# A change to a kernel

A Trainium2 kernel in Tile. Each change is traced through the code before it is run; then its result is given, and at the end why.

## The inputs

From the reference program:

~~~python
D_MODEL = 1024
BATCH = 1
SEQ = 1024
DEPTH = 2
GRID_W = 64
CTX_LEN = 256
EPS = 1e-6
N_MOD = 6
RET_HEADS = 4
RET_DK = 128
RET_DV = 128
RET_CHUNK = 128
ROPE_BASE = 10000.0
FNET_GROUPS = 4
FNET_CH = 128
DN_HEADS = 4
DN_DK = 128
DN_DV = 128
DN_CHUNK = 64
DN_CONV = 3
SGU_GROUPS = 4
SGU_CH = 128
SGU_CHUNK = 128
MOE_GROUPS = 4
MOE_EXP_PER_GROUP = 8
MOE_EXPERTS = MOE_GROUPS * MOE_EXP_PER_GROUP
MOE_TOP_K = 2
MOE_HIDDEN = 512
MOE_BLOCK = 128
RET_QK = RET_HEADS * RET_DK
RET_V = RET_HEADS * RET_DV
FNET_W = FNET_GROUPS * FNET_CH
E_K = RET_QK
E_V = 2 * RET_QK
E_G = 2 * RET_QK + RET_V
E_F = 2 * RET_QK + 2 * RET_V
EVEN_IN = E_F + FNET_W
EVEN_MIX = RET_V + FNET_W
DN_QK = DN_HEADS * DN_DK
DN_V = DN_HEADS * DN_DV
SGU_W = SGU_GROUPS * SGU_CH
O_K = DN_QK
O_V = 2 * DN_QK
O_Z = 2 * DN_QK + DN_V
O_A = O_Z + DN_V
O_U = O_A + 4 * DN_HEADS
O_S = O_U + SGU_W
ODD_IN = O_S + SGU_W
ODD_MIX = DN_V + SGU_W
kernel_name = 'hybrid_prefix_diffusion_block'
F32 = jnp.float32
~~~

## The kernel

This version passes the check below. Parts that the changes do not touch are left out, as marked.

~~~python
import math
from contextlib import ExitStack
import numpy as np
import concourse.bass as bass
import concourse.tile as tile
from concourse import mybir
F32 = mybir.dt.float32
F32R = mybir.dt.float32r
BF16 = mybir.dt.bfloat16
F16 = mybir.dt.float16
I32 = mybir.dt.int32
AF = mybir.ActivationFunctionType
OP = mybir.AluOpType
AX = mybir.AxisListType
PSUM = bass.MemoryType.PSUM
DRAM = bass.MemoryType.DRAM
P = 128
D = 1024
KD = D // P
NCTX = 256
NLAT = 1024
NTOK = NCTX + NLAT
EPS = 1e-6
BLKS = [(0, 256), (256, 512), (768, 512)]
def host_consts():
# ... lines 26 to 31 left out
    cs, sn = np.cos(ang).T.astype(np.float32), np.sin(ang).T.astype(np.float32)
# ... lines 33 to 53 left out
    for l in range(7):
        b = 1 << l
        blk = (i[:, None] // (2 * b)) == (i[None, :] // (2 * b))
        odd = (i // b) % 2 == 1
        low = blk & odd[:, None] & ~odd[None, :]
        if l == 0:
            mk += [(np.eye(128) - low) / 4096, (np.eye(128) - low.T) / 4096]
        else:
            mk += [(np.eye(128) - low)[:, ~odd] / 4096, (np.eye(128) - low.T)[:, odd] / 4096]
    c["lvl"] = np.concatenate(mk, 1).astype(np.float32)
    c["far"] = np.concatenate([np.where(i[:, None] <= i[None, :], 0.0, -1e30), np.where(i[:, None] >= i[None, :], 0.0, -1e30)], 1).astype(np.float32)
    c["desc"] = np.tile((8.0 - np.arange(8))[None], (128, 1)).astype(np.float32)
    c["iota"] = np.tile(np.arange(128)[None], (128, 1)).astype(np.float32)
# ... lines 67 to 72 stand in the diff
        self.dbg = dbg or {}
    def copy_act(self, out, in_, scale=1.0):
        self.nc.scalar.activation(out, in_, AF.Copy, scale=scale)
    def rsqrt(self, pool, x, n, name, scale=1.0, eps=EPS):
        v = self.nc.vector
        xe = pool.tile([P, n], F32, name=name + "_x", tag=name + "_x")
        xh = pool.tile([P, n], F32, name=name + "_h", tag=name + "_h")
        y = pool.tile([P, n], F32, name=name + "_y", tag=name + "_y")
        s = pool.tile([P, n], F32, name=name + "_s", tag=name + "_s")
        si = pool.tile([P, n], I32, name=name + "_i", tag=name + "_i")
        v.tensor_scalar(out=xe, in0=x, scalar1=scale, scalar2=eps, op0=OP.mult, op1=OP.add)
# ... lines 84 to 86 left out
        for _ in range(3):
# ... lines 88 to 91 left out
    def split(self, pool, raw, shape, name, scale=None):
        hi = pool.tile(shape, F32R, name=name + "h", tag=name + "h")
        lo = pool.tile(shape, F32R, name=name + "l", tag=name + "l")
        if scale is None:
            self.nc.scalar.activation(hi, raw, AF.Copy)
            self.nc.vector.tensor_tensor(out=lo, in0=raw, in1=hi.bitcast(F32), op=OP.subtract)
        else:
            self.nc.scalar.activation(hi, raw, AF.Copy, scale=scale)
            self.nc.vector.scalar_tensor_tensor(out=lo, in0=raw, scalar=scale, in1=hi.bitcast(F32), op0=OP.mult, op1=OP.subtract)
# ... lines 101 to 103 left out
        m(ps, lhsT=lh, rhs=rh, start=start, stop=False)
        m(ps, lhsT=lh, rhs=rl, start=False, stop=False)
        m(ps, lhsT=ll, rhs=rh, start=False, stop=stop)
    def run(self, upto=99):
        tc, nc = self.tc, self.nc
        with ExitStack() as st:
            self.cst = st.enter_context(tc.tile_pool(name="cst", bufs=1))
            self.dr = st.enter_context(tc.tile_pool(name="dr", bufs=1, space=DRAM))
            self.rt = st.enter_context(tc.tile_pool(name="rt", bufs=1))
            self.consts()
            self.ada_setup()
            self.xs = [self.t["ctx"][0, 0:128], self.t["ctx"][0, 128:256]] + [self.t["x"][0, i * 128:(i + 1) * 128] for i in range(8)]
            self.rawn = 2112
            with tc.tile_pool(name="raw", bufs=4, reuse_waits="tile") as self.raw:
                self.layer0_a()
                if upto <= 1:
                    return
                self.layer0_b()
                if upto <= 2:
                    self.nc.sync.dma_start(self.dbg["x1"], self.x1_d)
                    self.nc.sync.dma_start(self.dbg["h2"], self.h2_d)
                    self.nc.sync.dma_start(self.dbg["lgt"], self.lgt)
                    return
                self.layer1_pre()
                self.route(0, 0)
                self.moe(0, 0, self.layer1_ws)
            self.layer1_a()
            self.xs = [self.x2_d[i * P:(i + 1) * P, :] for i in range(10)]
            self.rawn = 2048
            with tc.tile_pool(name="rawb", bufs=4, reuse_waits="tile") as self.raw:
                self.layer1_b()
                self.route(1, 2)
                self.moe(1, 2)
            self.final()
    def consts(self):
# ... lines 139 to 141 left out
        self.id16 = self.cst.tile([P, P], F16, name="id16")
# ... lines 143 to 146 left out
        self.idm = self.cst.tile([P, P], F16, name="idm")
        nc.vector.tensor_scalar(out=self.idm, in0=self.ident, scalar1=-4096.0, scalar2=None, op0=OP.mult)
    def ada_setup(self):
# ... lines 150 to 156 left out
        self.mods = [self.dr.tile([2, 6144], F32, name=f"mod{i}") for i in range(2)]
# ... lines 158 to 161 left out
    def ada_steps(self, layer, blk, pool, ps):
        nc, t = self.nc, self.t
        box = {}
        def step(k):
            w = self.raw.tile([P, self.rawn], F32, name="raw", tag="raw")[:, 0:2048]
            nc.sync.dma_start(w, t["ada_w"][layer, k * P:(k + 1) * P, blk * 2048:(blk + 1) * 2048])
            if k == 0:
# ... lines 169 to 171 left out
                for j in range(4):
                    nc.tensor.matmul(acc[32 * j:32 * j + 32, :], lhsT=self.ident[0:4, j:j + 1].to_broadcast([4, 32]), rhs=b,
# ... lines 174 to 182 left out
            if blk == 0:
# ... lines 184 to 187 left out
                S, A = self.Sc[:, layer], self.Ac[:, layer]
                for i in range(2):
                    nc.vector.tensor_copy(S[:, i].rearrange("p (j q) -> p q j", q=4), tv[:, :, 0:2, i])
                    nc.vector.scalar_tensor_tensor(out=A[:, i].rearrange("p (j q) -> p q j", q=4), in0=tv[:, :, 2:4, i], scalar=1.0,
# ... lines 192 to 197 left out
    def bcast(self, pool, src, name, bufs=None):
        r = pool.tile([P, D], F32, name=name, tag=name, bufs=bufs)
        self.nc.sync.dma_start(r, src.to_broadcast([P, D]))
# ... lines 201 to 210 left out
    def transpose_in(self, ps, x, xt):
        nc = self.nc
        for half in range(2):
# ... lines 214 to 216 left out
            nc.scalar.activation(xt[:, half * 4:half * 4 + 4, :], tp, AF.Copy)
    def norm_T(self, wk, ps, x):
# ... lines 219 to 222 left out
        r = self.rsqrt(wk, ss, 1, "nr", scale=1.0 / D)
# ... lines 224 to 227 left out
    def modulate(self, layer, i, hT, xt):
# ... lines 229 to 235 left out
        nc.scalar.activation(hi, xt, AF.Copy)
        nc.vector.tensor_tensor(out=lo, in0=xt, in1=hi.bitcast(F32), op=OP.subtract)
    def hT_pool(self, st, name):
        hp = st.enter_context(self.tc.tile_pool(name=name, bufs=1, reuse_waits="tile"))
        return [tuple(hp.tile([P, KD, n], F32R, name=f"{name}{x}{b}") for x in "hl") for b, (t0, n) in enumerate(BLKS)]
    def wpiece(self, pool, W, c0, n=2):
# ... lines 242 to 244 left out
        for m in range(n):
            yield self.split(pool, raw[:, :, m * P:(m + 1) * P], [P, KD, P], "w")
    def layer0_a(self):
        tc, nc, t = self.tc, self.nc, self.t
        dr = self.dr
        self.qT_d = dr.tile([512, NTOK], F32, name="qT_d")
        self.kT_d = dr.tile([512, NTOK], F32, name="kT_d")
        self.v_d = dr.tile([NTOK, 512], F32, name="v_d")
        self.gT_d = dr.tile([512, NTOK], F32, name="gT_d")
        self.yT_d = dr.tile([512, NTOK], F32, name="yT_d")
        W = t["even_w_in"][0]
        pool = lambda s, **k: s.enter_context(tc.tile_pool(reuse_waits="tile", **k))
        with ExitStack() as st:
            hT = self.hT_pool(st, "hT")
            wsp = pool(st, name="w", bufs=3)
            sg = pool(st, name="sg", bufs=2)
            ps = pool(st, name="ips", bufs=1, space=PSUM)
            bg = []
            with ExitStack() as s2:
# ... lines 264 to 271 left out
                def wv_half(h):
# ... lines 273 to 275 left out
                    nc.scalar.activation(wvh[:, :, c], raw, AF.Copy)
                    nc.vector.tensor_tensor(out=wvl[:, :, c], in0=raw, in1=wvh[:, :, c].bitcast(F32), op=OP.subtract)
                xt = {}
                for i, f in enumerate(self.ada_steps(0, 0, sg, ps)):
# ... lines 280 to 284 left out
                self.modulate(0, 0, hT, xt.pop(0))
                wv_half(1)
                xt[2] = self.norm_T(wk, ps, xload(2))
                self.modulate(0, 1, hT, xt.pop(1))
                for blk in ((0, 1), (0, 2), (1, 0), (1, 1), (1, 2)):
                    bg += self.ada_steps(*blk, sg, ps)
                for i in range(10):
                    if i + 3 < 10:
                        xt[i + 3] = self.norm_T(wk, ps, xload(i + 3))
                    if i + 2 < 10:
                        self.modulate(0, i + 2, hT, xt.pop(i + 2))
# ... lines 296 to 300 left out
                    e = sg.tile([P, 512], F32, name="e", tag="e")
                    nc.scalar.activation(e, acc, AF.Copy)
                    nc.gpsimd.dma_start(self.v_d[i * P:(i + 1) * P, :], e)
                    if i >= 5:
                        bg.pop(0)()
            self.inproj0(st, hT, W, wsp, sg, ps, bg, pool)
    def inproj0(self, st, hT, W, wsp, sg, ps, bg, pool):
        tc, nc, t = self.tc, self.nc, self.t
        rp = pool(st, name="rp", bufs=1)
        fst = ExitStack()
# ... lines 311 to 320 left out
        seq = [(w, ch) for w in "fgkq" for ch in range(4)]
        for g in range(4):
            ch_todo.setdefault(g + 1, []).append(lambda g=g: ch_todo.setdefault(g + 2, []).insert(0, self.fnet(g, ft[g], fp, ps, chcs, tok, tokc)))
        pieces = None
        ret = None
        for s, (what, ch) in enumerate(seq):
            if what == "k" and ch == 0:
                fst.close()
# ... lines 329 to 331 left out
            if what == "q" and ch == 0:
                ret = self.ret_begin(ps)
            if ch % 2 == 0:
                pieces = self.wpiece(wsp, W, cols[what] + ch * P)
            wh, wl = next(pieces)
            if what == "f":
                ft[ch] = fp.tile([P, NTOK], F32, name="ft", tag="ft")
            for b, (t0, n) in enumerate(BLKS):
# ... lines 340 to 342 left out
                if what == "f":
                    nc.scalar.activation(ft[ch][:, t0:t0 + n], acc[:, 0:n], AF.Copy)
                else:
                    self.evac0(what, ch, b, t0, n, acc, sg, rope)
                if bg and (b or s % 2):
                    bg.pop(0)()
                if ret:
                    ret.pop(0)()
            for f in ch_todo.pop(s, []):
                f()
        for f in bg + ret:
            f()
    def evac0(self, what, ch, b, t0, n, acc, sg, rope):
        nc = self.nc
        e = sg.tile([P, 512], F32, name="e", tag="e")
        dst = {"q": self.qT_d, "k": self.kT_d, "g": self.gT_d}[what]
        if what in "qk" and b > 0:
            l0 = t0 - NCTX
            a = sg.tile([P, 512], F32, name="ra", tag="ra", bufs=1)
# ... lines 362 to 365 left out
        else:
            nc.scalar.activation(e[:, 0:n], acc[:, 0:n], AF.Silu if what == "g" else AF.Copy)
        nc.gpsimd.dma_start(dst[ch * P:(ch + 1) * P, t0:t0 + n], e[:, 0:n])
    def fnet(self, g, ft, fp, ps, chcs, tok, tokc):
# ... lines 370 to 375 left out
        for c2 in range(5):
# ... lines 377 to 379 left out
            nc.scalar.activation(ac if c2 == 0 else X[:, 2 * c2 - 2:2 * c2, :], p, AF.Copy)
        tt(out=gc[:, 0, :], in0=ac[:, 0, :], in1=ac[:, 1, :], op=OP.add)
        tt(out=gc[:, 1, :], in0=ac[:, 0, :], in1=ac[:, 1, :], op=OP.subtract)
        Y = fp.tile([P, 8, 256], F32, name="fx", tag="fx")
        A, S = OP.add, OP.subtract
        c = float(np.sqrt(np.float64(0.5)))
        re, im = slice(0, 128), slice(128, 256)
        tt(out=Y[:, 0:4], in0=X[:, 0:4], in1=X[:, 4:8], op=A)
        tt(out=Y[:, 4:8], in0=X[:, 0:4], in1=X[:, 4:8], op=S)
        Z = fp.tile([P, 8, 256], F32, name="fx", tag="fx")
        tt(out=Z[:, 0:2], in0=Y[:, 0:2], in1=Y[:, 2:4], op=A)
        tt(out=Z[:, 2:4], in0=Y[:, 0:2], in1=Y[:, 2:4], op=S)
        tt(out=Z[:, 4, re], in0=Y[:, 4, re], in1=Y[:, 6, im], op=A)
        tt(out=Z[:, 4, im], in0=Y[:, 4, im], in1=Y[:, 6, re], op=S)
        tt(out=Z[:, 6, re], in0=Y[:, 4, re], in1=Y[:, 6, im], op=S)
        tt(out=Z[:, 6, im], in0=Y[:, 4, im], in1=Y[:, 6, re], op=A)
        M = ac
        tt(out=M[:, 0], in0=Y[:, 5], in1=Y[:, 7], op=S)
        tt(out=M[:, 1], in0=Y[:, 5], in1=Y[:, 7], op=A)
        tt(out=Z[:, 5, re], in0=M[:, 0, re], in1=M[:, 1, im], op=A)
        tt(out=Z[:, 5, im], in0=M[:, 0, im], in1=M[:, 1, re], op=S)
        tt(out=Z[:, 7, re], in0=M[:, 1, re], in1=M[:, 0, im], op=A)
        tt(out=Z[:, 7, im], in0=M[:, 1, im], in1=M[:, 0, re], op=S)
        G = fp.tile([P, 8, 256], F32, name="fx", tag="fx")
        tt(out=G[:, 0], in0=Z[:, 0], in1=Z[:, 1], op=A)
        tt(out=G[:, 4], in0=Z[:, 0], in1=Z[:, 1], op=S)
        tt(out=G[:, 2, re], in0=Z[:, 2, re], in1=Z[:, 3, im], op=A)
        tt(out=G[:, 2, im], in0=Z[:, 2, im], in1=Z[:, 3, re], op=S)
        tt(out=G[:, 6, re], in0=Z[:, 2, re], in1=Z[:, 3, im], op=S)
        tt(out=G[:, 6, im], in0=Z[:, 2, im], in1=Z[:, 3, re], op=A)
        stt = v.scalar_tensor_tensor
        stt(out=G[:, 1], in0=Z[:, 5], scalar=c, in1=Z[:, 4], op0=OP.mult, op1=A)
        stt(out=G[:, 5], in0=Z[:, 5], scalar=-c, in1=Z[:, 4], op0=OP.mult, op1=A)
        stt(out=G[:, 3, re], in0=Z[:, 7, im], scalar=c, in1=Z[:, 6, re], op0=OP.mult, op1=A)
        stt(out=G[:, 3, im], in0=Z[:, 7, re], scalar=-c, in1=Z[:, 6, im], op0=OP.mult, op1=A)
        stt(out=G[:, 7, re], in0=Z[:, 7, im], scalar=-c, in1=Z[:, 6, re], op0=OP.mult, op1=A)
        stt(out=G[:, 7, im], in0=Z[:, 7, re], scalar=c, in1=Z[:, 6, im], op0=OP.mult, op1=A)
        def tokens():
            yT = fp.tile([P, 8, 256], F32, name="fx", tag="fx").rearrange("p a b -> p (a b)")[:, 0:NTOK]
            for q in range(3):
                n = 2 if q == 2 else 4
                p = ps.tile([P, 4, P], F32, name="fdf", tag="tp", bufs=2)
                for j in range(n):
                    src, tab, k1 = (gc, tokc, j) if q == 2 else (G, tok, 4 * q + j)
                    nc.tensor.matmul(p[:, j, :], lhsT=src[:, k1, re], rhs=tab[:, k1, 0, :], start=True, stop=False)
                    nc.tensor.matmul(p[:, j, :], lhsT=src[:, k1, im], rhs=tab[:, k1, 1, :], start=False, stop=True)
# ... lines 426 to 429 left out
                nc.scalar.activation(o, p[:, 0:n, :], AF.Copy)
            nc.gpsimd.dma_start(self.yT_d[g * P:(g + 1) * P, :], yT)
        return tokens
    def decay_tables(self, pool, tmp):
# ... lines 434 to 436 left out
        nc.sync.dma_start(lg, t["ret_decay_logit"].rearrange("a d h -> a (d h)").to_broadcast([P, 8]))
        nc.scalar.activation(lg, lg, AF.Exp, scale=-1.0)
# ... lines 439 to 449 left out
        nc.scalar.activation(self.gch, lg, AF.Exp, scale=128.0)
        E = tmp.tile([P, 2, 4, P], F32, name="dtab2")
# ... lines 452 to 461 left out
    def ret_begin(self, ps):
# ... lines 463 to 468 left out
        with tc.tile_pool(name="dtp", bufs=1, side="right", reuse_waits="tile") as tmp:
            self.decay_tables(b0, tmp)
        order = [1, 0] + list(range(9, 1, -1))
        st = [None]
# ... lines 473 to 598 left out
    def mix_split(self, wk, a, b):
# ... lines 600 to 602 left out
        for j, src in ((4, b), (0, a)):
            nc.scalar.activation(mh[:, j:j + 4], src, AF.Copy)
            nc.vector.tensor_tensor(out=ml[:, j:j + 4], in0=src, in1=mh[:, j:j + 4].bitcast(F32), op=OP.subtract)
        return mh, ml
    def outproj(self, layer, wk, ps, n, mh, ml, wo):
# ... lines 608 to 620 left out
        for nh in range(2):
            op = ps.tile([P, 512], F32, name="op", tag="op", bufs=2)
            for i, k in enumerate((4, 5, 6, 7, 0, 1, 2, 3)):
# ... lines 624 to 632 left out
        r = self.rsqrt(wk, ss, 1, "n2", scale=1.0 / D)
# ... lines 634 to 638 left out
    def router(self, wk, ps, n, h2):
        nc = self.nc
        hT = wk.tile([P, KD, P], F32, name="h2T", tag="h2T", bufs=1)
        for half in range(2):
# ... lines 643 to 645 left out
            nc.scalar.activation(hT[:, half * 4:half * 4 + 4], tp, AF.Copy)
# ... lines 647 to 650 left out
    def chunk_T(self, pool, src, n, tag, bufs=None):
        r = pool.tile([P, 4, P], F32, name=tag, tag=tag, bufs=bufs)
        self.nc.sync.dma_start(r, src.rearrange("(h p) t -> p h t", p=P)[:, :, n * P:(n + 1) * P])
        return r
    def flat(self, pool, src, tag, bufs=None):
        r = pool.tile([P, 4, P], F32, name=tag, tag=tag, bufs=bufs)
        self.nc.sync.dma_start(r.rearrange("p h c -> p (h c)"), src)
        return r
    def route(self, layer, t0):
# ... lines 660 to 662 left out
        NT = 10 - t0
# ... lines 664 to 674 left out
        with ExitStack() as st:
            w = st.enter_context(tc.tile_pool(name="rw", bufs=1))
            ps = st.enter_context(tc.tile_pool(name="rps", bufs=1, space=PSUM))
# ... lines 678 to 690 left out
            def bc(a, *sh):
                return a.to_broadcast([P, *sh])
# ... lines 693 to 702 left out
            d, sg = sm(NT, 4), sm(NT)
            tt(out=d, in0=lg, in1=bc(gm[:, :, None], NT, 4), op=OP.subtract)
            nc.scalar.activation(d, d, AF.Exp)
            red(out=sg, in_=d, op=OP.add, axis=AX.X)
            v.reciprocal(sg, sg)
# ... lines 708 to 715 left out
            tt(out=e2, in0=m2, in1=m1, op=OP.subtract)
# ... lines 717 to 719 left out
            tt(out=w1, in0=w1, in1=sg, op=OP.mult)
# ... lines 721 to 723 left out
            for k, o in ((0, o1), (1, o2)):
                f = sm(NT, 4, 8)
                tt(out=f, in0=bc(og[:, :, :, None], NT, 4, 8), in1=bc(o[:, :, None, :], NT, 4, 8), op=OP.mult)
                oh.append(f.rearrange("p n g e -> p n (g e)"))
# ... lines 728 to 750 left out
            with tc.tile_pool(name="rw2", bufs=4) as w2:
# ... lines 752 to 757 left out
            lf = sm(32)
            v.tensor_copy(lf, ls[:, 0])
            self.slot_index(w, lf, self.sidx, self.gidx, 32)
            nb, ni = sm(32), sm(32, dt=I32)
            ts(out=nb, in0=rk[:, NT], scalar1=127.0, scalar2=None, op0=OP.add)
            v.tensor_copy(ni, nb)
            ts(out=ni, in0=ni, scalar1=7, scalar2=None, op0=OP.arith_shift_right)
            v.tensor_copy(nb, ni)
            ts(out=nb, in0=nb, scalar1=-1.0, scalar2=0.0, op0=OP.add, op1=OP.max)
            cu = [sm(32), sm(32)]
            v.tensor_copy(cu[0], nb)
# ... lines 769 to 778 left out
            tt(out=g2, in0=ge, in1=bc(nb[:, None, :], 20, 32), op=OP.mult)
            red(out=bj, in_=g2, op=OP.add, axis=AX.X)
            tt(out=bj, in0=self.iota[:, 0:20], in1=bj, op=OP.subtract)
# ... lines 782 to 787 left out
    def slot_index(self, w, lf, sidx, gidx, n):
        v = self.nc.vector
        e = w.tile([P, n], F32, name="sl_e", tag="sl_e")
        v.tensor_scalar(out=e, in0=lf, scalar1=0.0, scalar2=1048577.0, op0=OP.is_equal, op1=OP.mult)
        v.scalar_tensor_tensor(out=e, in0=lf, scalar=-1.0, in1=e, op0=OP.add, op1=OP.add)
        v.tensor_copy(sidx, e)
        v.tensor_scalar(out=gidx, in0=sidx, scalar1=1, scalar2=None, op0=OP.arith_shift_right)
    def moe(self, layer, t0, tail=None):
        tc, nc, t = self.tc, self.nc, self.t
        v = nc.vector
        NT = 10 - t0
# ... lines 799 to 801 left out
        self.y2_d = self.dr.tile([2 * NR, D], F32, name=f"y2_d{layer}")
        with ExitStack() as st:
            pool = lambda **k: st.enter_context(tc.tile_pool(reuse_waits="tile", **k))
# ... lines 805 to 811 left out
            for i in range(NX):
                xe.append(xp.tile([P, D], F32, name=f"xe{i}"))
                nc.gpsimd.memset(xe[i], 0.0)
            nw = [0]
            def load(src, w=None):
                if w is None:
# ... lines 818 to 820 left out
                nc.sync.dma_start(w, src.rearrange("o (k p) c -> p (o k) c", p=P))
# ... lines 822 to 831 left out
            def parts(w, after=None):
                for k in range(0, 4, 2):
# ... lines 834 to 836 left out
                    for j in range(2):
                        yield k + j, hi[:, j], lo[:, j]
            def rows_T(x):
                xh = wk.tile([P, KD, P], F32R, name="xTh", tag="xTh")
                xl = wk.tile([P, KD, P], F32R, name="xTl", tag="xTl")
                for h in range(2):
# ... lines 843 to 845 left out
                    nc.scalar.activation(xh[:, h * 4:h * 4 + 4], tp, AF.Copy)
                    v.tensor_tensor(out=xl[:, h * 4:h * 4 + 4], in0=tp, in1=xh[:, h * 4:h * 4 + 4].bitcast(F32), op=OP.subtract)
                return xh, xl
            def gate_up(xT, w, after=[None] * 6):
                acc = []
                for i, nm in enumerate("gu"):
# ... lines 852 to 856 left out
                    acc.append(a)
# ... lines 858 to 868 left out
            def down(aT, w, gate, after=[None] * 6):
                y = wk.tile([P, D], F32, name="ye", tag="ye")
                for h in range(2):
# ... lines 872 to 874 left out
                    nc.scalar.activation(y[:, h * 512:(h + 1) * 512], acc, AF.Copy, scale=gate)
# ... lines 876 to 894 left out
    def moe_rest(self, NT, wk, xp, ps, xe, load, halves, gather, scatter, rows_T, gate_up, act, act_T, down):
# ... lines 896 to 898 left out
        lf = xp.tile([P, 2], F32, name="lfo")
# ... lines 900 to 905 left out
        def slots():
            v.scalar_tensor_tensor(out=sel, in0=self.iota[:, 0:20], scalar=jc, in1=self.ovb, op0=OP.is_equal, op1=OP.mult)
            v.tensor_reduce(out=eb, in_=sel, op=OP.add, axis=AX.X)
            v.tensor_scalar(out=kk, in0=self.key, scalar1=eb, scalar2=None, op0=OP.subtract)
# ... lines 910 to 915 left out
            v.tensor_copy(lf, ls)
            self.slot_index(wk, lf[:, 0:1], si, gi, 1)
# ... lines 918 to 923 left out
        with tc.For_i(0, nov, 1) as j:
# ... lines 925 to 927 left out
            v.tensor_copy(gc, lf[:, 1:2])
# ... lines 929 to 933 left out
    def layer1_pre(self):
        self.wst = ExitStack()
        self.wring = self.wst.enter_context(self.tc.tile_pool(name="wring", bufs=4, side="right", reuse_waits="tile"))
    def layer1_ws(self):
# ... lines 938 to 940 left out
        for cols in ([(2576, 264)], [(2840, 248), (2048, 16)]):
# ... lines 942 to 948 left out
            nc.scalar.activation(hi, raw, AF.Copy)
            nc.vector.tensor_tensor(out=lo, in0=raw, in1=hi.bitcast(F32), op=OP.subtract)
            self.ws.append([w.rearrange("p (k c) -> p k c", k=KD) for w in (hi, lo)])
    def layer1_a(self):
        tc, nc, t = self.tc, self.nc, self.t
        v = nc.vector
        dr = self.dr
        self.x2_d = dr.tile([NTOK, D], F32, name="x2_d")
        self.kT_d = dr.tile([512, NTOK], F32, name="kT1_d")
        self.qT_d = dr.tile([512, NTOK], F32, name="qT1_d")
        self.zT_d = dr.tile([512, NTOK], F32, name="zT1_d")
        self.uT_d = dr.tile([512, NTOK], F32, name="uT1_d")
        self.s_d = dr.tile([NTOK, 512], F32, name="s1_d")
        self.gsT_d = dr.tile([512, NTOK], F32, name="gsT1_d")
        self.v_d = dr.tile([NTOK, 512], F32, name="v1_d")
# ... lines 964 to 970 stand in the diff
        with ExitStack() as st:
            hT = self.hT_pool(st, "hU")
            raw = pool(st, name="raw1", bufs=2)
            cp = pool(st, name="cp1", bufs=1)
            sg = pool(st, name="sg1", bufs=2)
            ps = pool(st, name="ips1", bufs=1, space=PSUM)
            self.abt = cp.tile([P, 10, 16], F32, name="abt")
            with ExitStack() as s2:
                wk = pool(s2, name="nx1", bufs=2)
                G2 = None
                for i in range(10):
# ... lines 982 to 984 left out
                    self.inproj_s(sg, ps, i, hT)
            self.inproj1(st, hT, raw, cp, sg, ps, pool)
        self.wst.close()
    def combine(self, wk, ps, i, G2):
# ... lines 989 to 1002 left out
        r = self.rsqrt(wk, ss, 1, "nr", scale=1.0 / D)
        nc.scalar.activation(y[:, 1], x, AF.Copy, scale=r)
# ... lines 1005 to 1007 left out
    def inproj_s(self, sg, ps, i, hT):
# ... lines 1009 to 1011 left out
        if i == 1:
# ... lines 1013 to 1016 left out
            ac = sg.tile([16, 256], F32, name="ac", tag="e")
            nc.scalar.activation(ac, acc[0:16, 0:256], AF.Copy)
# ... lines 1019 to 1024 left out
        s = sg.tile([P, 512], F32, name="s", tag="e")
        for half, w in enumerate(self.ws):
# ... lines 1027 to 1034 left out
    def sgu(self, sg, ps, i, wsT, sb):
        nc = self.nc
        v = nc.vector
        s = self.flat(sg, self.s_d[i * P:(i + 1) * P, :], "e")
        s6 = sg.tile([P, 4, 6], F32, name="s6", tag="s6")
        mv = sg.tile([P, 4, 2], F32, name="mv", tag="mv")
        for g in range(4):
            v.bn_stats(out=s6[:, g, :], in_=s[:, g, :])
            v.bn_aggr(out=mv[:, g, :], in_=s6[:, g, :])
        r = self.rsqrt(sg, mv[:, :, 1], 4, "sr")
        for g in range(4):
            v.tensor_scalar(out=s[:, g, :], in0=s[:, g, :], scalar1=mv[:, g, 0:1], scalar2=r[:, g:g + 1], op0=OP.subtract, op1=OP.mult)
        tp = ps.tile([P, 4, P], F32, name="tp", tag="tp", bufs=2)
        for g in range(4):
            nc.tensor.matmul(tp[:, g, :], lhsT=s[:, g, :], rhs=wsT[:, g, :], start=True, stop=True)
        v.tensor_tensor(out=s, in0=tp, in1=sb, op=OP.add)
        nc.gpsimd.dma_start(self.gsT_d.rearrange("(g p) t -> p g t", p=P)[:, :, i * P:(i + 1) * P], s)
    def inproj1(self, st, hT, raw, cp, sg, ps, pool):
        tc, nc, t = self.tc, self.nc, self.t
        v = nc.vector
        W = t["odd_w_in"][0]
        cw = cp.tile([P, 12, 3], F32, name="cw")
        for j in range(3):
# ... lines 1058 to 1082 stand in the diff
                    r = raw.tile([P, KD, P], F32, name="raw1", tag="raw1")
                    nc.sync.dma_start(r, W[:, c0 + ch * P:c0 + ch * P + P].rearrange("(k p) c -> p k c", p=P))
                    w = self.wring.tile([P, 2112], F32R, name="wr", tag="ws")[:, 0:2048].rearrange("p (s k c) -> p s k c", s=2, k=KD)
                    nc.scalar.activation(w[:, 0], r, AF.Copy)
                    v.tensor_tensor(out=w[:, 1], in0=r, in1=w[:, 0].bitcast(F32), op=OP.subtract)
                    yield what, ch, conv, w
        it = pieces()
        nxt = next(it)
        nb = 0
        while nxt:
            what, ch, conv, w = nxt
            nxt = next(it, None)
            for b, (t0, n) in enumerate(BLKS):
                if b == 0 and what not in "kv":
                    continue
                acc = ps.tile([P, 512], F32, name="acc", tag="acc", bufs=3)
                for k in range(KD):
                    self.mm3(acc[:, 0:n], w[:, 0, k, :], w[:, 1, k, :], hT[b][0][:, k, :], hT[b][1][:, k, :], k == 0, k == KD - 1)
                if conv is None:
                    e = sg.tile([P, 512], F32, name="e", tag="e")
                    nc.scalar.activation(e, acc, AF.Silu if what == "z" else AF.Gelu)
# ... lines 1104 to 1126 stand in the diff
        v = nc.vector
        L = NCTX if b == 0 else NLAT
        if b < 2:
            self.xr = sg.tile([P, NLAT + 2], F32, name="xr", tag="xr")
            v.memset(self.xr[:, 0:1], 0.0)
            v.memset(self.xr[:, L + 1:L + 2], 0.0)
        xr = self.xr
        o = 1 + (512 if b == 2 else 0)
        nc.scalar.activation(xr[:, o:o + n], acc[:, 0:n], AF.Copy)
        if b == 1:
            return
        y = sg.tile([P, NLAT], F32, name="cy", tag="cy", bufs=1)[:, 0:L]
        c = conv + ch
# ... lines 1140 to 1144 left out
        if what == "v":
            for j in range(0, L // P, 4):
# ... lines 1147 to 1150 left out
                e = sg.tile([P, 4, P], F32, name="e", tag="e")
                nc.scalar.activation(e[:, 0:m], tp[:, 0:m], AF.Copy)
                t0 = g0 + j * P
                nc.gpsimd.dma_start(self.v_d[t0:t0 + m * P, ch * P:(ch + 1) * P].rearrange("(m p) c -> p m c", p=P), e[:, 0:m])
        else:
            nc.gpsimd.dma_start((self.kT_d if what == "k" else self.qT_d)[ch * P:(ch + 1) * P, g0:g0 + L], y)
    def dn_gates(self, cp, gp, ps):
# ... lines 1158 to 1160 left out
        al = gp.tile([P, 8], F32, name="al")
        dt = gp.tile([P, 8], F32, name="dtb")
        nc.sync.dma_start(al, t["dn_a_log"].rearrange("a d h -> a (d h)").to_broadcast([P, 8]))
        nc.sync.dma_start(dt, t["dn_dt_bias"].rearrange("a d h -> a (d h)").to_broadcast([P, 8]))
        tri = gp.tile([P, 3, P], F32, name="tri3")
# ... lines 1166 to 1168 left out
        self.far = gp.tile([P, 2, P], F32, name="far")
        nc.sync.dma_start(self.far, t["k_far"].rearrange("p (d c) -> p d c", d=2))
        def T(name, pool=gp):
            return pool.tile([P, 10, 8], F32, name=name)
        x, u, gl = T("gx_"), T("gu_"), T("gl_")
        self.beta, self.G, self.eg, self.et, self.el, self.c1 = [T(n, rt) for n in ("dbeta", "dG", "deg", "det", "del", "dc1")]
        bc = lambda a: a[:, None, :].to_broadcast([P, 10, 8])
# ... lines 1176 to 1179 left out
        nc.scalar.activation(u, u, AF.Exp, scale=-1.0)
        nc.scalar.activation(self.beta, self.abt[:, :, 8:16], AF.Exp, scale=-1.0)
# ... lines 1182 to 1189 left out
            nc.tensor.matmul(g[:, 0, :, 4 * d:4 * d + 4], lhsT=tri[:, d], rhs=gl[:, :, 4 * d:4 * d + 4], start=True, stop=True)
        nc.tensor.matmul(g[:, 1], lhsT=tri[:, 2], rhs=gl, start=True, stop=True)
        v.tensor_copy(self.G, g[:, 0])
        nc.scalar.activation(self.eg, g[:, 0], AF.Exp)
        nc.scalar.activation(self.el, g[:, 1], AF.Exp)
        v.tensor_tensor(out=x, in0=g[:, 1], in1=self.G, op=OP.subtract)
        nc.scalar.activation(self.et, x, AF.Exp)
        v.scalar_tensor_tensor(out=self.c1, in0=self.beta, scalar=-1.0, in1=self.eg, op0=OP.mult, op1=OP.mult)
        tp = ps.tile([80, 3, P], F32, name="gtp", tag="tp", bufs=2)
        for j, src in enumerate((self.G, self.beta, self.eg)):
            nc.tensor.transpose(tp[:, j, :], src.rearrange("p a b -> p (a b)"), self.ident)
# ... lines 1201 to 1222 stand in the diff
    def dn_prep_begin(self, pp):
        self.pm = {}
        for l in range(1, 7):
            for d in range(2):
                p = self.pm[l, d] = pp.tile([P, 4, P], F16, name=f"pm{l}{d}")
                self.nc.vector.tensor_copy(p, self.id16[:, None, :].to_broadcast([P, 4, P]))
    def dn_prep(self, pp, ps, n):
        nc = self.nc
        v = nc.vector
        b4 = lambda a: a[:, :, None].to_broadcast([P, 4, P])
        m4 = lambda a, w=P: a[:, None, :].to_broadcast([P, 4, w])
        kT = self.chunk_T(pp, self.kT_d, n, "kT1")
        tp = ps.tile([P, 4, P], F32, name="tp", tag="tp", bufs=2)
        for h in range(4):
            nc.tensor.transpose(tp[:, h, :], kT[:, h, :], self.ident)
        kx = pp.tile([P, 2, 4, P], F32, name="kx1", tag="kx1")
        ss = pp.tile([P, 4], F32, name="kss", tag="kss")
        nc.scalar.activation(kx[:, 0], tp, AF.Square)
# ... lines 1241 to 1246 stand in the diff
        nc.scalar.activation(kx[:, 0], tp, AF.Copy)
        nc.gpsimd.dma_start(self.kx_d[n], kx.rearrange("p s h c -> p (s h c)"))
# ... lines 1249 to 1268 stand in the diff
                Tc = self.half(T[d], l, d)
                for h in range(4):
                    nc.tensor.matmul(blk(pq[:, d])[:, h], lhsT=A[d][:, h, :], rhs=Tc[:, h], start=True, stop=True)
                v.tensor_tensor(out=self.half(self.pm[l, d], l, d), in0=blk(pq[:, d]), in1=blk(m4(self.lvc[:, l - 1, d, :], 64)), op=OP.mult)
            for d in range(2):
                tu = ps.tile([P, 2, 4, 64], F32, name="tu", tag="tu", bufs=2)
                pm = self.pm[l, d]
                pc, Uc = self.half(pm, l, d), self.half(U[d], l, 1 - d)
                for h in range(4):
                    nc.tensor.matmul(blk(tu[:, 0])[:, h], lhsT=U[d][:, h, :], rhs=pc[:, h], start=True, stop=True)
                for h in range(4):
# ... lines 1280 to 1303 stand in the diff
    def dn_attn(self, pp, ps, n):
        nc = self.nc
        v = nc.vector
        m = n - 2
        qT = self.chunk_T(pp, self.qT_d, n, "kT1")
        kx = self.flat(pp, self.kx_d[n, :, 0:512], "kq1")
        sq = pp.tile([P, 4, P], F32, name="sq1", tag="R32")
        nc.scalar.activation(sq, qT, AF.Square)
        pq = ps.tile([P, 4], F32, name="qn", tag="tp", bufs=2)
# ... lines 1313 to 1325 stand in the diff
    def layer1_b(self):
        tc, nc, t = self.tc, self.nc, self.t
        v = nc.vector
        pool = lambda s, **k: s.enter_context(tc.tile_pool(reuse_waits="tile", **k))
        with ExitStack() as st:
            b1 = pool(st, name="c1", bufs=1)
            ck = pool(st, name="ck", bufs=2)
            wk = pool(st, name="cw", bufs=1)
            ps = pool(st, name="cps", bufs=1, space=PSUM)
            nw = b1.tile([P, 1], F32, name="dnw")
            nc.sync.dma_start(nw, t["dn_norm_w"].rearrange("a p -> p a"))
            S = [ck.tile([P, 4, P], F32, name=f"S{d}", bufs=1) for d in range(2)]
            self.OF = {}
            o0, o1 = list(range(10)), [1, 0] + list(range(9, 1, -1))
# ... lines 1340 to 1343 left out
            def out_step():
# ... lines 1345 to 1348 left out
                if 0 < i < 9:
                    hh[i - 1] = self.outproj(1, wk, ps, todo[i - 1], *mm.pop(i - 1), wo)
                if i > 1:
                    self.router(wk, ps, todo[i - 2], hh.pop(i - 2))
            for j in range(10):
                for d, n in ((0, o0[j]), (1, o1[j])):
                    self.dn_chunk(ck, ps, n, d, S[d], j)
                    if n >= 2:
                        left[n] -= 1
                        if left[n] == 0:
                            todo.append(n)
# ... lines 1360 to 1364 left out
            while at[0] < 10:
                out_step()
    def dn_chunk(self, wk, ps, n, d, S, j):
# ... lines 1368 to 1370 left out
        b4 = lambda a: a[:, :, None].to_broadcast([P, 4, P])
# ... lines 1372 to 1374 left out
        vv = self.flat(wk, self.v_d[n * P:(n + 1) * P, :], "vv")
        U = self.flat(wk, self.U_d[2 * n + d], "U")
# ... lines 1377 to 1384 left out
        for h in range(4):
            nc.tensor.matmul(p[:, h, :], lhsT=U[:, h, :], rhs=vv[:, h, :], start=True, stop=True)
        vn = U
        nc.scalar.activation(vn, p, AF.Copy)
# ... lines 1389 to 1405 left out
        if m >= 0:
            if n in self.OF:
                v.tensor_tensor(out=self.OF[n], in0=o, in1=self.OF[n], op=OP.add)
            else:
                self.OF[n] = wk.tile([P, 4, P], F32, name=f"OF{n}", bufs=1)
                nc.scalar.activation(self.OF[n], o, AF.Copy)
    def dn_out(self, wk, ps, n):
# ... lines 1413 to 1415 left out
        b4 = lambda a: a[:, :, None].to_broadcast([P, 4, P])
# ... lines 1417 to 1429 left out
        r = self.rsqrt(wk, ss, 4, "qr", scale=1.0 / 128)
# ... lines 1431 to 1437 left out
    def final(self):
        tc, nc, t = self.tc, self.nc, self.t
        v = nc.vector
        with tc.tile_pool(name="fin", bufs=3, reuse_waits="tile") as wk, tc.tile_pool(name="fin1", bufs=1, reuse_waits="tile") as w1:
            fw = self.bcast(w1, t["final_norm_w"].rearrange("(a d) -> a d", a=1), "fw")
            G2 = self.bcast(w1, self.mod_row(1, 0, 5), "G2")
            for i in range(8):
# ... lines 1445 to 1453 left out
                r = self.rsqrt(wk, ss, 1, "nr", scale=1.0 / D)
# ... lines 1455 to 1459 left out
def kernel(**inputs):
# ... lines 1461 to 1473 left out
    with tile.TileContext(nc) as tc:
        Emit(tc, t, out).run()
    r = _run(nc, [arrays], core_ids=[0])
    return r.results[0]["out_0"]
~~~

## The check

Each version is built for the chip and then run in the instruction-level simulator with its race detector on. The run must end, and the outputs must be finite and agree with the reference within bounds. A version can fail by a data race, a semaphore race, a deadlock, NaN or inf, wrong values, a read of memory that it has not written, or a refusal by the build. The simulator fills memory that was never written with NaN and refuses most reads of bytes that still belong to an earlier tile. Tile gives a tile its slot at its first write; tiles of one tag take their slots in the order in which the code first writes them, while other ready work may be reordered; a deadlock over slots is found when the kernel is built.

## Change 1, to the kernel above

~~~diff
--- before.py
+++ after.py
@@ -67,6 +67,16 @@
     c["tokv"] = (2.0 * (np.arange(10)[None] * 128 + i[:, None]) + 1).astype(np.float32)
     return c
 CONSTS = host_consts()
+class Lane:
+    def __init__(self, gens, n):
+        self.wait, self.live, self.n = list(gens), [], n
+    def run(self, times):
+        for _ in range(times):
+            while self.wait and len(self.live) < self.n:
+                self.live.append(self.wait.pop(0))
+            if not self.live:
+                return
+            self.live = [g for g in self.live if (g() if callable(g) else next(g, 0) is None)]
 class Emit:
     def __init__(self, tc, t, out, dbg=None):
         self.tc, self.nc, self.t, self.out = tc, tc.nc, t, out
@@ -964,7 +974,6 @@
         self.kx_d = dr.tile([10, P, 1024], F32, name="kx_d")
         self.row_d = dr.tile([3, 80, P], F32, name="row_d")
         self.E_d = dr.tile([20, P, 512], F32, name="E_d")
-        self.Eb_d = dr.tile([20, P, 512], F32, name="Eb_d")
         self.U_d = dr.tile([20, P, 512], F32, name="U_d")
         self.qa_d = dr.tile([16, P, 1024], F32, name="qa_d")
         pool = lambda s, **k: s.enter_context(tc.tile_pool(reuse_waits="tile", **k))
@@ -1058,25 +1067,25 @@
             nc.sync.dma_start(cw[:, :, j], t["dn_conv_w"][0, j:j + 1, :].rearrange("a (b p) -> p (a b)", p=P))
         self.lv0 = cp.tile([P, 2, P], BF16, name="lv0")
         self.lvc = cp.tile([P, 6, 2, 64], BF16, name="lvc")
-        gst = ExitStack()
+        pst, gst = ExitStack(), ExitStack()
         gp = pool(gst, name="gp", bufs=1)
-        lf = gp.tile([P, 1024], F32, name="lvf")
+        dp = pool(gst, name="dp", bufs=3)
+        lf = dp.tile([P, 1024], F32, name="lvf", tag="dec")
         nc.sync.dma_start(lf, t["k_lvl"])
         v.tensor_copy(self.lv0, lf[:, 0:256].rearrange("p (d c) -> p d c", d=2))
         v.tensor_copy(self.lvc, lf[:, 256:1024].rearrange("p (l d c) -> p l d c", l=6, d=2))
-        wsT = gp.tile([P, 4, P], F32, name="wsT")
+        wsT = cp.tile([P, 4, P], F32, name="wsT")
         wsr = sg.tile([P, 4, P], F32, name="e", tag="e")
         nc.sync.dma_start(wsr, t["sgu_w"][0].rearrange("g p q -> p g q"))
         tp = ps.tile([P, 4, P], F32, name="tp", tag="tp", bufs=2)
         for g in range(4):
             nc.tensor.transpose(tp[:, g, :], wsr[:, g, :], self.ident)
         nc.scalar.activation(wsT, tp, AF.Copy)
-        sb = gp.tile([P, 4, P], F32, name="sb")
+        sb = cp.tile([P, 4, P], F32, name="sb")
         nc.sync.dma_start(sb, t["sgu_b"].rearrange("a g p -> a (g p)").to_broadcast([P, 512]).rearrange("q (g p) -> q g p", g=4))
         self.dn_gates(cp, gp, ps)
-        bg = [lambda n=n, d=d: self.dn_decay(gp, n, d) for n in range(10) for d in range(2)]
-        bg += [lambda n=n: self.sgu(sg, ps, n, wsT, sb) for n in range(2, 10)]
-        pst = ExitStack()
+        order = (0, 1, 9, 2, 8, 3, 7, 4, 6, 5)
+        decay = Lane([lambda n=n: self.dn_decay(dp, n) for n in order], 1)
         def pieces():
             for what, c0, conv in (("k", 512, 4), ("v", 1024, 8), ("q", 0, 0), ("z", 1536, None), ("u", 2064, None)):
                 for ch in range(4):
@@ -1104,23 +1113,24 @@
                     nc.gpsimd.dma_start((self.zT_d if what == "z" else self.uT_d)[ch * P:(ch + 1) * P, t0:t0 + n], e)
                 else:
                     self.conv1(sg, ps, what, ch, b, n, conv, cw, acc)
-                q = 2 if what == "k" else (1 if nb % 2 else 0)
-                for _ in range(min(q, len(bg))):
-                    bg.pop(0)()
                 nb += 1
-            if what == "k" and ch == 3:
-                for f in bg:
-                    f()
-                gst.close()
-                pp = pool(pst, name="pp1", bufs=1)
-                self.dn_prep_begin(pp)
-                bg = []
-                for n in (0, 1, 9, 2, 8, 3, 7, 4, 6, 5):
-                    bg += [lambda n=n: self.dn_prep(pp, ps, n)]
-            if what == "q" and ch == 3:
-                bg += [lambda n=n: self.dn_attn(pp, ps, n) for n in range(2, 10)]
-        for f in bg:
-            f()
+                if what == "k":
+                    decay.run(1)
+                    if nb == 12:
+                        gst.close()
+                        pp = pool(pst, name="pp1", bufs=1)
+                        self.dn_prep_begin(pp)
+                        prep = Lane([self.dn_prep(pp, ps, n) for n in order], 2)
+                        sgu = Lane([lambda n=n: self.sgu(sg, ps, n, wsT, sb) for n in range(2, 10)], 1)
+                        attn = Lane([self.dn_attn(pp, ps, n) for n in order if n >= 2], 1)
+                    continue
+                prep.run(2)
+                if nb % 4 == 0:
+                    sgu.run(1)
+                if what in "zu":
+                    attn.run(1)
+        for lane in (prep, sgu, attn):
+            lane.run(999)
         pst.close()
     def conv1(self, sg, ps, what, ch, b, n, conv, cw, acc):
         nc = self.nc
@@ -1201,22 +1211,18 @@
         rw = gp.tile([80, 3, P], F32, name="rw_")
         v.tensor_copy(rw, tp)
         nc.gpsimd.dma_start(self.row_d.rearrange("j r c -> r j c"), rw)
-    def dn_row(self, pool, j, n, d, tag, bufs=None):
-        r = pool.tile([P, 4, P], F32, name=tag, tag=tag, bufs=bufs)
-        src = self.row_d[j, n * 8 + d * 4:n * 8 + d * 4 + 4, :].rearrange("(a r) c -> a (r c)", a=1)
-        self.nc.sync.dma_start(r.rearrange("p h c -> p (h c)"), src.to_broadcast([P, 512]))
+    def dn_row(self, pool, j, n, d, tag, bufs=None, nd=1):
+        r = pool.tile([P, 4 * nd, P], F32, name=tag, tag=tag, bufs=bufs)
+        src = self.row_d[j, n * 8 + d * 4:n * 8 + d * 4 + 4 * nd, :].rearrange("(a r) c -> a (r c)", a=1)
+        self.nc.sync.dma_start(r.rearrange("p h c -> p (h c)"), src.to_broadcast([P, 512 * nd]))
         return r
-    def dn_decay(self, gp, n, d):
-        nc = self.nc
-        g = self.dn_row(gp, 0, n, d, "E1", bufs=2)
-        br = self.dn_row(gp, 1, n, d, "br1", bufs=2)
-        for h in range(4):
-            c = d * 4 + h
-            nc.vector.scalar_tensor_tensor(out=g[:, h, :], in0=g[:, h, :], scalar=self.G[:, n, c:c + 1], in1=self.far[:, d, :], op0=OP.subtract, op1=OP.min)
+    def dn_decay(self, dp, n):
+        nc = self.nc
+        g = self.dn_row(dp, 0, n, 0, "dec", nd=2)
+        for c in range(8):
+            nc.vector.scalar_tensor_tensor(out=g[:, c, :], in0=g[:, c, :], scalar=self.G[:, n, c:c + 1], in1=self.far[:, c // 4, :], op0=OP.subtract, op1=OP.min)
         nc.scalar.activation(g, g, AF.Exp)
-        nc.gpsimd.dma_start(self.E_d[2 * n + d], g.rearrange("p h c -> p (h c)"))
-        nc.gpsimd.tensor_tensor(out=br, in0=g, in1=br, op=OP.mult)
-        nc.gpsimd.dma_start(self.Eb_d[2 * n + d], br.rearrange("p h c -> p (h c)"))
+        nc.gpsimd.dma_start(self.E_d[2 * n:2 * n + 2].rearrange("d p c -> p d c"), g.rearrange("p (d h) c -> p d (h c)", d=2))
     def half(self, a, l, odd):
         b = 1 << l
         return a.rearrange("p h (n t b) -> p h n t b", t=2, b=b)[:, :, :, odd, :]
@@ -1241,6 +1247,7 @@
         v.tensor_reduce(out=ss, in_=kx[:, 0], op=OP.add, axis=AX.X)
         r = self.rsqrt(pp, ss, 4, "kr")
         v.tensor_tensor(out=kx[:, 1], in0=tp, in1=b4(r), op=OP.mult)
+        yield
         tp = ps.tile([P, 4, P], F32, name="tp", tag="tp", bufs=2)
         for h in range(4):
             nc.tensor.transpose(tp[:, h, :], kx[:, 1, h, :], self.ident)
@@ -1249,20 +1256,26 @@
         kk = ps.tile([P, 4, P], F32, name="kk", tag="tp", bufs=2)
         for h in range(4):
             nc.tensor.matmul(kk[:, h, :], lhsT=kx[:, 0, h, :], rhs=kx[:, 0, h, :], start=True, stop=True)
+        yield
         A, Al, T, U = {}, {}, {}, {}
         for d in range(2):
-            AT = self.flat(pp, self.Eb_d[2 * n + d], "E1", bufs=2)
+            AT = self.flat(pp, self.E_d[2 * n + d], "E1", bufs=3)
+            br = self.dn_row(pp, 1, n, d, "br1", bufs=2)
+            nc.gpsimd.tensor_tensor(out=AT, in0=AT, in1=br, op=OP.mult)
             A[d], Al[d], T[d], U[d] = [pp.tile([P, 4, P], F16, name=f"{x}16{d}", tag=f"{x}16{d}", bufs=2) for x in ("A", "L", "T", "U")]
             v.tensor_tensor(out=AT, in0=kk, in1=AT, op=OP.mult)
             nc.gpsimd.affine_select(out=AT, in_=AT, pattern=[[0, 4], [1, P]], base=0, channel_multiplier=-1, compare_op=OP.not_equal, fill=1.0)
             nc.scalar.activation(A[d], AT, AF.Copy, scale=4096.0)
             v.scalar_tensor_tensor(out=Al[d], in0=AT, scalar=4096.0, in1=A[d], op0=OP.mult, op1=OP.subtract)
             v.tensor_tensor(out=U[d], in0=A[d], in1=m4(self.lv0[:, 1 - d, :]), op=OP.mult)
+        yield
+        for d in range(2):
             tq = ps.tile([P, 4, P], F16, name="tq", tag="tu", bufs=2)
             for h in range(4):
                 nc.tensor.transpose(tq[:, h, :], U[d][:, h, :], self.id16)
             nc.scalar.activation(T[d], tq, AF.Copy)
         for l in range(1, 7):
+            yield
             pq = ps.tile([P, 2, 4, 64], F32, name="pq", tag="pq")
             blk = lambda a: a.rearrange("p h (n b) -> p h n b", b=1 << l)
             for d in range(2):
@@ -1280,24 +1293,30 @@
                     nc.tensor.matmul(blk(tu[:, 1])[:, h], lhsT=pm[:, h, :], rhs=Uc[:, h], start=True, stop=True)
                 nc.scalar.activation(self.half(T[d], l, d), blk(tu[:, 0]), AF.Copy)
                 nc.scalar.activation(Uc, blk(tu[:, 1]), AF.Copy)
+        yield
+        Rh, Rl, Wd = {}, {}, {}
         for d in range(2):
             p = ps.tile([P, 4, P], F32, name="rs", tag="tu", bufs=2)
             for h in range(4):
                 nc.tensor.matmul(p[:, h, :], lhsT=A[d][:, h, :], rhs=T[d][:, h, :], start=True, stop=False)
                 nc.tensor.matmul(p[:, h, :], lhsT=Al[d][:, h, :], rhs=T[d][:, h, :], start=False, stop=False)
                 nc.tensor.matmul(p[:, h, :], lhsT=self.idm, rhs=self.id16, start=False, stop=True)
-            Rh, Rl, Wd = [pp.tile([P, 4, P], F16, name=x, tag=x) for x in ("Rh", "Rl", "Wd")]
-            nc.scalar.activation(Rh, p, AF.Copy, scale=-1.0)
-            v.scalar_tensor_tensor(out=Rl, in0=p, scalar=-1.0, in1=Rh, op0=OP.mult, op1=OP.subtract)
+            Rh[d], Rl[d], Wd[d] = A[d], Al[d], T[d]
+            nc.scalar.activation(Rh[d], p, AF.Copy, scale=-1.0)
+            v.scalar_tensor_tensor(out=Rl[d], in0=p, scalar=-1.0, in1=Rh[d], op0=OP.mult, op1=OP.subtract)
+        yield
+        for d in range(2):
             p = ps.tile([P, 4, P], F32, name="rw", tag="tu", bufs=2)
             for h in range(4):
-                nc.tensor.matmul(p[:, h, :], lhsT=Rh[:, h, :], rhs=U[d][:, h, :], start=True, stop=True)
-            nc.scalar.activation(Wd, p, AF.Copy, scale=1.0 / 4096)
+                nc.tensor.matmul(p[:, h, :], lhsT=Rh[d][:, h, :], rhs=U[d][:, h, :], start=True, stop=True)
+            nc.scalar.activation(Wd[d], p, AF.Copy, scale=1.0 / 4096)
+        yield
+        for d in range(2):
             p = ps.tile([P, 4, P], F32, name="ru", tag="tu", bufs=2)
             for h in range(4):
-                nc.tensor.matmul(p[:, h, :], lhsT=Rh[:, h, :], rhs=U[d][:, h, :], start=True, stop=False)
-                nc.tensor.matmul(p[:, h, :], lhsT=Rl[:, h, :], rhs=U[d][:, h, :], start=False, stop=False)
-                nc.tensor.matmul(p[:, h, :], lhsT=Rh[:, h, :], rhs=Wd[:, h, :], start=False, stop=True)
+                nc.tensor.matmul(p[:, h, :], lhsT=Rh[d][:, h, :], rhs=U[d][:, h, :], start=True, stop=False)
+                nc.tensor.matmul(p[:, h, :], lhsT=Rl[d][:, h, :], rhs=U[d][:, h, :], start=False, stop=False)
+                nc.tensor.matmul(p[:, h, :], lhsT=Rh[d][:, h, :], rhs=Wd[d][:, h, :], start=False, stop=True)
             R = pp.tile([P, 4, P], F32, name="R32", tag="R32")
             v.scalar_tensor_tensor(out=R, in0=p, scalar=1.0 / 4096, in1=U[d], op0=OP.mult, op1=OP.add)
             nc.gpsimd.dma_start(self.U_d[2 * n + d], R.rearrange("p h c -> p (h c)"))
@@ -1313,13 +1332,14 @@
         for h in range(4):
             nc.tensor.matmul(pq[:, h:h + 1], lhsT=sq[:, h, :], rhs=self.one, start=True, stop=True)
         v.tensor_copy(self.rq[:, m, :], self.rsqrt(pp, pq, 4, "kr"))
+        yield
         p = ps.tile([P, 4, P], F32, name="kq", tag="tp", bufs=2)
         for h in range(4):
             nc.tensor.matmul(p[:, h, :], lhsT=kx[:, h, :], rhs=qT[:, h, :], start=True, stop=True)
         for d in range(2):
             qa = pp.tile([P, 2, 4, P], F32, name="qa1", tag="kx1", bufs=1)
-            E = self.flat(pp, self.E_d[2 * n + d], "E1", bufs=2)
-            eg = self.dn_row(pp, 2, n, d, "E1", bufs=2)
+            E = self.flat(pp, self.E_d[2 * n + d], "E1", bufs=3)
+            eg = self.dn_row(pp, 2, n, d, "br1", bufs=2)
             nc.gpsimd.tensor_tensor(out=qa[:, 0], in0=qT, in1=eg, op=OP.mult)
             v.tensor_tensor(out=qa[:, 1], in0=p, in1=E, op=OP.mult)
             nc.gpsimd.dma_start(self.qa_d[2 * m + d], qa.rearrange("p s h c -> p (s h c)"))
~~~

### Trace

1. Hunks in order.
 - `Lane`: new scheduling class.
 - `Eb_d`: DRAM tile dropped.
 - `inproj1`: `lvf` goes to pool `dp` (tag `dec`, 3 bufs), `wsT`/`sb` go to `cp`, and the `bg` list becomes lanes.
 - Main loop: `decay` in the k blocks, then `prep`, `sgu`, `attn`.
 - `dn_row`: gains `nd`.
 - `dn_decay`: both directions in one [P,8,P] tile, no `Eb` product.
 - `dn_prep`: yields, `E1` at 3 bufs, new `br1`, and `Rh/Rl/Wd` alias `A/Al/T`.
 - `dn_attn`: one yield, `eg` under tag `br1`.

2. `Lane.run`. The filter is `g() if callable(g) else next(g, 0) is None`. `dn_decay` and `sgu` return None, so each runs once and is dropped. A generator at a bare `yield` gives None and stays; an exhausted one gives 0 and leaves. Refilling happens at the next pass.

3. Block counts. `nb` rises before the lanes run. k has 4 channels × 3 blocks, nb 1 to 12, so `decay.run(1)` gets 12 turns for 10 entries and all of `E_d` is issued before `gst.close()` at nb = 12. The k branch always hits `continue`, so `prep` is defined before its first use at nb = 13. v is 13–24, q 25–32, z 33–40, u 41–48. All `kT_d` rows are issued by nb = 12, because `conv1` precedes the lane code.

4. `dn_decay`. `row_d[0, n*8 : n*8+8]` is 8 rows × 128 = 1024 values, matching `[P, 512 * nd]`; n = 9 ends at row 80, exactly the extent. Column c takes `self.G[:, n, c:c+1]` and `far[:, c // 4]`, the old `d*4+h` and `d`. The store views `E_d[2n:2n+2]` as [p, 2, 512] and g as `p d (h c)`, so each direction lands in its old row. `lvf` is 1024 fp32, the same size as a `dec` tile.

5. Lifetimes past `gst.close()`. `sgu` now runs later and reads `wsT` and `sb`; both are in `cp`. `self.far` is read only by decay. `beta`, `G` and the rest come from `rt`. `Eb_d` has no reader left in the printed lines; the left-out part of `dn_chunk` cannot be checked for one.

6. Prep values. Previously `Eb = exp(..) * beta row`; now AT loads E, `br` is row set 1 and GpSimd multiplies SBUF by SBUF before `in0=kk`. The product is the same and GpSimd touches no PSUM. `Rh[d] = A[d]` is written after the matmuls that read `A[d]`, `Al[d]`, `T[d]` into p; later matmuls use only Rh, Rl, U, Wd. Tile orders these reuses within a tile as write-after-read. All are F16 [P,4,P], as before. The aliasing closes.

7. Two live generators. `dn_prep` has 12 yields (3, then 6 in the level loop, then 3), so 13 segments; 5 pairs need 65 passes. `prep.run(2)` over nb 13–48 gives 72. Pairs start at passes 1, 14, 27, 40, 53, i.e. nb 13, 19, 26, 32, 39.

8. Does `kx1`, with one buffer, deadlock? Generator a's `kx` crosses the first yield, and b's `kx` comes in the same pass.
 - b's Square waits for a's `kx` to be released, which needs a's second segment.
 - `tp` has 2 slots. a's first `tp` is free after its own reads; b's first `tp` holds the other.
 - a's second `tp` takes the free slot, is copied to `kx[:, 0]` and goes; `kk` takes that slot and its matmuls read `kx[:, 0]`. None of that needs b's `kx`.
 - Once `kk` and the `kx_d` store finish, a's `kx` is free and b proceeds.
 The order of first writes per tag (a then b) holds. No cycle.

9. `kk` crosses the second yield, so both `tp` slots can be held at once. Another `tp` user placed between segments 2 and 3 then waits. Segments 2/3 fall at passes 2/3, 15/16, 28/29, 41/42, 54/55. Only 54/55 has such a user: `attn`'s `qn` at nb = 39. It waits for segment 3, which needs `E1`, `br1` and the `A/L/T/U` slots, none held by that attn. Segment 3 uses no `tp`, so both `kk` tiles drain. `A16` and its kin have 2 buffers for 2 live generators, and a new pair starts only after both end.
 For the first yield, only pass 40 (nb 32) lets something between: `sgu`'s `tp`, which takes the free slot and finishes by itself.

10. Attn against prep on `kT1` and `kx1`, one buffer each. `attn` holds `qT` (tag `kT1`) over its yield and then writes `qa` (tag `kx1`). A prep first segment between attn's halves would put its `kT` behind `qT` and `qa` behind its `kx`: a cycle. Does it occur? Attn halves: first at odd nb from 33, second at even nb. Prep starts in or after z: only pass 53, at nb = 39, and `prep.run(2)` precedes `attn.run(1)` there. The previous attn ended at nb = 38; passes 53 and 54 finish both `kx` uses before the attn first half at 39. At nb = 40, passes 55 and 56 are segments 3 and 4, using neither tag. Pass 40 precedes attn entirely and pass 41 precedes attn at nb 33. The cycle is never formed.

11. Attn inputs. All `qT_d` is issued by nb = 32. `kx_d[9]` and later entries: pair (6,5) stores `kx_d` at nb = 39, attn 6 starts at nb 45. 16 attn turns serve 8 × 2 halves, `sgu` gets 9 turns for 8. `E1` and `br1` tiles are used inside their segment. The trailing `run(999)` finds nothing to cross.

12. Shared `pm[l, d]`. Each level segment rewrites its half and consumes it in the same segment; the other half stays identity. The partner's rewrite is a tracked write-after-read. `pq`, `tu`, `R32` are segment-local. PSUM tags still sum to acc 3, tp 2, tu 2, pq 1 = 8 banks.

13. Space. During pp: `E1` +2 KiB, `br1` +4 KiB, `Rh/Rl/Wd` −3 KiB, `cp` +4 KiB: about +7 KiB. hT 80, wring 33, raw1 8, sg about 17, cp about 7, pp about 48 make roughly 193 KiB of the 208 KiB the Trainium skill gives as usable. `cst` and `rt` are partly left out, so the total cannot be closed; some risk stays.

14. Weighing. No ordering or value fault was found. The riskiest access is `qa` under tag `kx1` with `qT` under `kT1` across the yield; it closes because `prep.run(2)` stands before `attn.run(1)` and the last pair starts at nb = 39, between two attn items. What remains is the unclosed space sum and left-out lines. Forecast: it passes.

Verdict before the run: it passes the check (chance of passing: 80 in 100).

### Result

The version passed the check.

## Why change 1 passed

A near version produced NaN or inf:

~~~text
NonfiniteError: Eb_d_11582 has 65536 nan elements, 100%
~~~

From that version to this one (the hunks that bear on the fault; 4 others are left out):

~~~diff
--- before.py
+++ after.py
@@ -77,5 +77,5 @@
             if not self.live:
                 return
-            self.live = [g for g in self.live if next(g, 0) is None]
+            self.live = [g for g in self.live if (g() if callable(g) else next(g, 0) is None)]
 class Emit:
     def __init__(self, tc, t, out, dbg=None):
@@ -1086,10 +1085,6 @@
         nc.sync.dma_start(sb, t["sgu_b"].rearrange("a g p -> a (g p)").to_broadcast([P, 512]).rearrange("q (g p) -> q g p", g=4))
         self.dn_gates(cp, gp, ps)
-        self.dn_prep_begin(pp)
         order = (0, 1, 9, 2, 8, 3, 7, 4, 6, 5)
-        decay = Lane([self.dn_decay(pp, n, d) for n in order for d in range(2)], 1)
-        prep = Lane([self.dn_prep(pp, ps, n) for n in order], 2)
-        sgu = Lane([self.sgu(sg, ps, n, wsT, sb) for n in range(2, 10)], 1)
-        attn = Lane([self.dn_attn(pp, ps, n) for n in order if n >= 2], 1)
+        decay = Lane([lambda n=n: self.dn_decay(dp, n) for n in order], 1)
         def pieces():
             for what, c0, conv in (("k", 512, 4), ("v", 1024, 8), ("q", 0, 0), ("z", 1536, None), ("u", 2064, None)):
@@ -1121,5 +1116,12 @@
                 nb += 1
                 if what == "k":
-                    decay.run(2)
+                    decay.run(1)
+                    if nb == 12:
+                        gst.close()
+                        pp = pool(pst, name="pp1", bufs=1)
+                        self.dn_prep_begin(pp)
+                        prep = Lane([self.dn_prep(pp, ps, n) for n in order], 2)
+                        sgu = Lane([lambda n=n: self.sgu(sg, ps, n, wsT, sb) for n in range(2, 10)], 1)
+                        attn = Lane([self.dn_attn(pp, ps, n) for n in order if n >= 2], 1)
                     continue
                 prep.run(2)
@@ -1128,6 +1130,7 @@
                 if what in "zu":
                     attn.run(1)
-        for lane in (decay, prep, sgu, attn):
+        for lane in (prep, sgu, attn):
             lane.run(999)
+        pst.close()
     def conv1(self, sg, ps, what, ch, b, n, conv, cw, acc):
         nc = self.nc
@@ -1209,21 +1212,16 @@
         v.tensor_copy(rw, tp)
         nc.gpsimd.dma_start(self.row_d.rearrange("j r c -> r j c"), rw)
-    def dn_row(self, pool, j, n, d, tag, bufs=None):
-        r = pool.tile([P, 4, P], F32, name=tag, tag=tag, bufs=bufs)
-        src = self.row_d[j, n * 8 + d * 4:n * 8 + d * 4 + 4, :].rearrange("(a r) c -> a (r c)", a=1)
-        self.nc.sync.dma_start(r.rearrange("p h c -> p (h c)"), src.to_broadcast([P, 512]))
+    def dn_row(self, pool, j, n, d, tag, bufs=None, nd=1):
+        r = pool.tile([P, 4 * nd, P], F32, name=tag, tag=tag, bufs=bufs)
+        src = self.row_d[j, n * 8 + d * 4:n * 8 + d * 4 + 4 * nd, :].rearrange("(a r) c -> a (r c)", a=1)
+        self.nc.sync.dma_start(r.rearrange("p h c -> p (h c)"), src.to_broadcast([P, 512 * nd]))
         return r
-    def dn_decay(self, gp, n, d):
-        nc = self.nc
-        g = self.dn_row(gp, 0, n, d, "E1", bufs=3)
-        br = self.dn_row(gp, 1, n, d, "br1", bufs=1)
-        for h in range(4):
-            c = d * 4 + h
-            nc.vector.scalar_tensor_tensor(out=g[:, h, :], in0=g[:, h, :], scalar=self.G[:, n, c:c + 1], in1=self.far[:, d, :], op0=OP.subtract, op1=OP.min)
+    def dn_decay(self, dp, n):
+        nc = self.nc
+        g = self.dn_row(dp, 0, n, 0, "dec", nd=2)
+        for c in range(8):
+            nc.vector.scalar_tensor_tensor(out=g[:, c, :], in0=g[:, c, :], scalar=self.G[:, n, c:c + 1], in1=self.far[:, c // 4, :], op0=OP.subtract, op1=OP.min)
         nc.scalar.activation(g, g, AF.Exp)
-        nc.scalar.dma_start(self.E_d[2 * n + d], g.rearrange("p h c -> p (h c)"))
-        nc.vector.tensor_tensor(out=br, in0=g, in1=br, op=OP.mult)
-        nc.gpsimd.dma_start(self.Eb_d[2 * n + d], br.rearrange("p h c -> p (h c)"))
-        yield
+        nc.gpsimd.dma_start(self.E_d[2 * n:2 * n + 2].rearrange("d p c -> p d c"), g.rearrange("p (d h) c -> p d (h c)", d=2))
     def half(self, a, l, odd):
         b = 1 << l
@@ -1262,5 +1260,7 @@
         A, Al, T, U = {}, {}, {}, {}
         for d in range(2):
-            AT = self.flat(pp, self.Eb_d[2 * n + d], "E1", bufs=3)
+            AT = self.flat(pp, self.E_d[2 * n + d], "E1", bufs=3)
+            br = self.dn_row(pp, 1, n, d, "br1", bufs=2)
+            nc.gpsimd.tensor_tensor(out=AT, in0=AT, in1=br, op=OP.mult)
             A[d], Al[d], T[d], U[d] = [pp.tile([P, 4, P], F16, name=f"{x}16{d}", tag=f"{x}16{d}", bufs=2) for x in ("A", "L", "T", "U")]
             v.tensor_tensor(out=AT, in0=kk, in1=AT, op=OP.mult)
~~~

The easiest place to break is the producer count. Every `E_d` slab must be written in code order before a `dn_prep` entry reads it. `decay.run(1)` is reached 12 times in the k blocks and the lane holds 10 lambdas. `dn_decay` returns None, so the filter `g() if callable(g) else ...` drops each after one turn. All 20 slabs are therefore issued before `prep` is created under `if nb == 12`.

The near version shows what this prevents. Its `dn_decay` ended in `yield`, so each of the 20 generators cost two turns: one that worked and returned None, one that returned 0. `decay.run(2)` over 12 blocks gave 24 turns, hence 12 generators, covering n = 0, 1, 9, 2, 8, 3. The rest waited for the trailing `for lane in (decay, prep, sgu, attn)`, while `prep`, with the yields printed here, reached the third segment of n = 7 in its 42nd pass, at nb = 33. It then loaded `Eb_d` before any code had written it.

The message's 65536 NaN elements equal 128 × 512, one slab, all unwritten; the slab is likely `Eb_d[14]`, since the message gives no index. What decides is the order in the code: Tile can order a read only after writes already in the program. The NaN fill is the checker's rule.

On a chip. No chip run of this version is shown, and a pass in the simulator leaves that open.

The trace in hindsight. The forecast was right. Step 3 decided it, 12 turns for 10 entries, resting on step 2's finding that a callable is dropped after one run. Steps 7 to 11 recount correctly: 13 segments, 65 of 72 passes, the last pair starting at nb = 39, and `attn` for n = 6 at nb = 45. The result settles the open space sum of step 13 and the doubt in step 5 about an `Eb_d` reader in left-out lines of `dn_chunk`; both had rested on unprinted code. The pass also agrees with step 10's claim that the `kT1`/`kx1` cycle does not form.

To carry over. When straight-line producers become lane items advanced a fixed number of turns, count the turns each item costs, including the one that only exhausts a generator ending in `yield`, and check that each consumer's own producer is issued before the turn in which that consumer reads.
